# A change to a kernel

A Trainium2 kernel in raw Bass. Each change is traced through the code before it is run; then its result is given, and at the end why.

## The inputs

From the reference program:

~~~python
D_MODEL = 1024
BATCH = 1
SEQ = 1024
DEPTH = 1
DEC_BATCH = 8
DEC_SEQ = 1
PAST_LEN = 8192
PAGE_SIZE = 128
GLA_HEADS = 4
GLA_DK = 64
GLA_DV = 128
GLA_LOWRANK = 16
GLA_TAU = 16.0
GLA_CHUNK = 64
GLA_QK = GLA_HEADS * GLA_DK
GLA_V = GLA_HEADS * GLA_DV
ML_HEADS = 4
ML_D = 128
ML_CHUNK = 64
ML_W = ML_HEADS * ML_D
S5_GROUP = 16
S5_GROUPS = 32
S5_P = 64
S5_WIDTH = S5_GROUP * S5_GROUPS
MEM_LEN = 256
X_HEADS = 4
X_DH = D_MODEL // X_HEADS
D_FF = 2816
CONV_W = 3
EPS = 1e-6
NEG_BIG = -1e30
IN_SPLIT_SIZES = (GLA_QK, GLA_QK, GLA_V, GLA_V, GLA_LOWRANK,
                  ML_W, ML_W, ML_W, ML_W, ML_HEADS, ML_HEADS,
                  S5_WIDTH, D_MODEL, D_MODEL, D_MODEL)
W_IN_COLS = sum(IN_SPLIT_SIZES)
kernel_name = 'hybrid_gla_mlstm_s5_decoder_step'
~~~

The reference program's inputs, by name, type and shape:

~~~text
x_prompt: float32 [1, 1024, 1024]
x_sample: float32 [8, 1, 1024]
mem_prompt: float32 [1, 256, 1024]
cache_mem_k: float32 [1, 8, 256, 4, 256]
cache_mem_v: float32 [1, 8, 256, 4, 256]
state_gla: float32 [1, 8, 4, 64, 128]
state_mlstm_c: float32 [1, 8, 4, 128, 128]
state_mlstm_n: float32 [1, 8, 4, 128]
state_mlstm_m: float32 [1, 8, 4]
state_s5_re: float32 [1, 8, 32, 64]
state_s5_im: float32 [1, 8, 32, 64]
state_ffn_conv: float32 [1, 8, 2, 5632]
norm_mix: float32 [1, 1024]
w_in: float32 [1, 1024, 7192]
w_gla_alpha: float32 [1, 16, 256]
b_gla_alpha: float32 [1, 256]
gla_head_norm: float32 [1, 512]
b_mlstm_i: float32 [1, 4]
b_mlstm_f: float32 [1, 4]
mlstm_head_norm: float32 [1, 512]
s5_lam_re: float32 [1, 32, 64]
s5_lam_im: float32 [1, 32, 64]
s5_log_dt: float32 [1, 32]
s5_b_re: float32 [1, 32, 64, 16]
s5_b_im: float32 [1, 32, 64, 16]
s5_c_re: float32 [1, 32, 16, 64]
s5_c_im: float32 [1, 32, 16, 64]
s5_d: float32 [1, 512]
s5_w_glu: float32 [1, 512, 512]
w_branch_a: float32 [1, 512, 1024]
w_branch_b: float32 [1, 512, 1024]
w_branch_c: float32 [1, 512, 1024]
w_out: float32 [1, 1024, 1024]
norm_cross: float32 [1, 1024]
norm_mem: float32 [1, 1024]
w_cq: float32 [1, 1024, 1024]
w_ck: float32 [1, 1024, 1024]
w_cv: float32 [1, 1024, 1024]
w_co: float32 [1, 1024, 1024]
norm_ffn: float32 [1, 1024]
w_ffn_up: float32 [1, 1024, 5632]
ffn_conv_w: float32 [1, 3, 5632]
ffn_conv_b: float32 [1, 5632]
w_ffn_down: float32 [1, 2816, 1024]
norm_final: float32 [1024]
~~~

## The kernel

This version passes the check below. Parts that the changes do not touch are left out, as marked.

~~~python
import concourse.bass as bass
from concourse import mybir
from contextlib import ExitStack
import math
import numpy as np
F32 = mybir.dt.float32
F32R = mybir.dt.float32r
U8 = mybir.dt.uint8
ACT = mybir.ActivationFunctionType
ALU = mybir.AluOpType
AX = mybir.AxisListType
D = 1024
T = 1024
B = 8
N = T + B
TG, NTG = 344, 3
KT = D // 128
# ... lines 18 to 23 left out
LEVELS = 8
# ... lines 25 to 47 left out
O_XH = BASE
O_XL = O_XH + KT * N * 4
# ... lines 50 to 53 left out
O_TMP = O_WPL + N * 4
O_RB = O_TMP + 2 * N * 4
# ... lines 56 to 60 left out
ARENA = (229344 - O_ARENA) // 4
# ... lines 62 to 89 left out
def program(nc, I, O):
    ctx = ExitStack()
    with ctx:
# ... lines 93 to 98 left out
        XH = at("XH", [128, KT, N], O_XH, F32R)
        XL = at("XL", [128, KT, N], O_XL, F32R)
# ... lines 101 to 104 left out
        TMP = at("TMP", [128, 2, N], O_TMP)
        RB = at("RB", [128, N], O_RB)
# ... lines 107 to 114 left out
        CF = cst("CF", [128, 4, 128])
        IDENT, MASKNEG, ONES = (CF[:, k, :] for k in (0, 2, 3))
        LVL = cst("LVL", [128, LEVELS, 128], U8, 1)
        SC = cst("SC", [128, 64])
        GAIN = SC[:, 0:40].rearrange("p (a b) -> p a b", b=8)
        BALPHA, GLAN, MLN, S5D = SC[:, 40:42], SC[:, 42:46], SC[:, 46:50], SC[:, 50:54]
        SGN, EPSC, BIF, NSGN = SC[:, 54:55], SC[:, 55:56], SC[:, 56:57], SC[:, 57:58]
        WALPHA = cst("WALPHA", [16, 256])
        NRM = cst("NRM", [128, 16])
        UNIT, MASKR = cst("UNIT", [128, 128], F32R), cst("MASKR", [128, 128], F32R)
        PICK = cst("PICK", [128, 8], F32R)
        def area(name, shape, first, dt=F32):
            assert first + math.prod(shape[1:]) <= ARENA, (name, first + math.prod(shape[1:]), ARENA)
            return at(name, shape, O_ARENA + 4 * first, dt)
        def acc(slot):
            return ps[:, 3 * slot:3 * slot + 3, 0:TG]
        def t3(ap):
            return ap.rearrange("p (a b) -> p a b", b=TG)
        def two(k):
            return ps[:, k:k + 2, :].rearrange("p a (c i) -> p (a c) i", i=128)
        consts_in = sem("consts_in")
        w_loaded = [sem("w_loaded0"), sem("w_loaded1")]
        w_hi, w_lo = sem("w_hi"), sem("w_lo")
        acc_ready, acc_free = sem("acc_ready"), [sem("acc_free0"), sem("acc_free1")]
        sq_ready, norm_dve, norm_pe, norm_act = sem("sq_ready"), sem("norm_dve"), sem("norm_pe"), sem("norm_act")
        norm_tail, norm_rb = sem("norm_tail"), sem("norm_rb")
        xn_ready, xh_ready, xl_ready = sem("xn_ready"), sem("xh_ready"), sem("xl_ready")
        act_step, dve_step = sem("act_step"), sem("dve_step")
        block = ctx.enter_context(nc.Block())
        def evacuated(eng, groups):
            eng.wait_ge(acc_free[0], (groups + 1) // 2)
            eng.wait_ge(acc_free[1], groups // 2)
        def sp_weights(sp):
            def slab(j):
                if j >= 2:
                    sp.wait_ge(w_lo, j - 1)
                sp.dma_start(WRAW[:, j % 2], I["wslabs"][j]).then_inc(w_loaded[j % 2], 16)
            def toeplitz(q):
                sp.wait_ge(s5_zero, 2)
                sp.wait_ge(s5_act, s5_out("gk", q + 1))
                for t in range(8):
                    o_ = 16 * (7 - t)
                    sp.dma_start(TT[0:128 - o_, t, :], GK[o_:128, :]).then_inc(tt_in, 16)
            sp.dma_start(SC[:], I["sc"]).then_inc(sc_in, 16)
            first = FILL_SLAB[-1] + 5
            for j in range(first):
                if j - 4 in FILL_SLAB:
                    g = FILL_SLAB.index(j - 4)
# ... lines 163 to 168 stand in the diff
                            toeplitz(q)
            assert (N_SLABS - first) % 2 == 0 and first % 2 == 1
            with sp.Fori(0, (N_SLABS - first) // 2) as i:
                for s in range(2):
                    sp.wait_ge(w_lo, i * 2 + s + first - 1)
                    src = I["wslabs"][bass.ds(i * 2 + s + first, 1)].rearrange("a p k m -> (a p) k m")
                    sp.dma_start(WRAW[:, (s + 1) % 2], src).then_inc(w_loaded[(s + 1) % 2], 16)
        def act_hi(act, n, slot, loaded, done):
            act.wait_ge(w_loaded[slot], loaded)
            if done is not None:
                act.wait_ge(acc_ready, done)
            nc.scalar.activation(WH[:, slot], WRAW[:, slot], ACT.Copy).then_inc(w_hi, 1)
        def dve_lo(dve, n, slot):
            dve.wait_ge(w_hi, n + 1)
            nc.vector.tensor_tensor(WL[:, slot], WRAW[:, slot], WH[:, slot].bitcast(F32),
                                    ALU.subtract).then_inc(w_lo, 1)
        def split_step(pe, out, slot, xh, xl, w, k, nk):
            for t in range(len(out)):
                pe.matmul(out[t], WH[:, slot, w, :], xh(k, t), start=(k == 0), stop=False)
                pe.matmul(out[t], WH[:, slot, w, :], xl(k, t), start=False, stop=False)
            for t in range(len(out)):
                last = pe.matmul(out[t], WL[:, slot, w, :], xh(k, t), start=False, stop=(k == nk - 1))
            return last
        def split_product(pe, out, slot, xh, xl, k0, nk, step=1):
            for k in range(nk):
                last = split_step(pe, out, slot, xh, xl, k0 + k * step, k, nk)
            return last
        def xh_cols(k, t):
            return XH[:, k, t * TG:(t + 1) * TG]
        def xl_cols(k, t):
            return XL[:, k, t * TG:(t + 1) * TG]
        def banks(slot):
            return [ps[:, 3 * slot + t, 0:TG] for t in range(NTG)]
        fl_ready, fl_free, fl_stored = sem("fl_ready"), sem("fl_free"), sem("fl_stored")
        def staged(g):
            return (STAGE if g < 12 else STAGE2)[:, :]
        def filled(point):
            return sum(k for p, k in FILL[:FILL_AT[point] + 1])
        def fill_bank(g):
            return (g + 1) % 2 if g < 4 else 0
        def pe_fill(pe, point):
            done = filled(point)
            for f in range(done - FILL[FILL_AT[point]][1], done):
                g, k = divmod(f, KT)
                if k == 0:
                    pe.wait_ge(w_lo, FILL_SLAB[g] + 1)
                    if g < 2:
                        evacuated(pe, G_SU + 3 + g)
# ... lines 217 to 226 left out
                act.wait_ge(fl_ready, g + 1)
                if g:
                    act.wait_ge(fl_stored, 16 * g)
                nc.scalar.activation(t3(staged(g)), acc(fill_bank(g)), ACT.Copy, scale=FILL_SCALE[g]).then_inc(fl_free, 1)
                act_hi(act, n + 2, n % 2, 16 * (n // 2 + 2), None)
        def dve_fill(dve, point):
            for g in groups_in(point):
                dve_lo(dve, FILL_SLAB[g] + 2, FILL_SLAB[g] % 2)
        def pe_project(pe, n0, g0, count, xh=None, xl=None):
            xh, xl = xh or xh_cols, xl or xl_cols
            def one(n, free, slot, gslot):
                pe.wait_ge(w_lo, n + 1)
                pe.wait_ge(acc_free[gslot], free)
                split_product(pe, banks(gslot), slot, xh, xl, 0, KT).then_inc(acc_ready, 1)
            if count > 1:
                with pe.Fori(0, count // 2) as i:
                    for s in range(2):
                        one(i * 2 + (n0 + s), i + (g0 + s) // 2, (n0 + s) % 2, (g0 + s) % 2)
            if count % 2:
                one(n0 + count - 1, (g0 + count - 1) // 2, (n0 + count - 1) % 2, (g0 + count - 1) % 2)
        def act_project(act, n0, g0, count, dst, z0, scale=1.0):
            def one(n, g, slot, gslot, z, half):
                act.wait_ge(acc_ready, g + 1)
                nc.scalar.activation(t3(dst[:, bass.ts(z, N)]), acc(gslot), ACT.Copy,
                                     scale=scale).then_inc(acc_free[gslot], 1)
                act_hi(act, n + 2, slot, half, None)
            if count > 1:
                with act.Fori(0, count // 2) as i:
                    for s in range(2):
                        one(i * 2 + (n0 + s), i * 2 + (g0 + s), (n0 + s) % 2, (g0 + s) % 2,
                            i * 2 + (z0 + s), i * 16 + 16 * ((n0 + s) // 2 + 2))
            if count % 2:
                c = count - 1
                one(n0 + c, g0 + c, (n0 + c) % 2, (g0 + c) % 2, z0 + c, 16 * ((n0 + c) // 2 + 2))
        def dve_project(dve, n0, count):
            if count > 1:
                with dve.Fori(0, count // 2) as i:
                    for s in range(2):
                        dve_lo(dve, i * 2 + (n0 + s + 2), (n0 + s) % 2)
            if count % 2:
                dve_lo(dve, n0 + count + 1, (n0 + count - 1) % 2)
        def pe_start(pe, n0, g0, ks, xl):
            for s in range(2):
                n, g = n0 + s, g0 + s
                pe.wait_ge(w_lo, n + 1)
                pe.wait_ge(acc_free[g % 2], g // 2)
                for k in range(KT):
                    if s == 0:
                        pe.wait_ge(xl_ready, KT * ks + k + 1)
# ... lines 276 to 282 stand in the diff
                    pe.wait_ge(acc_free[(g0 + s) % 2], (g0 + s) // 2)
                if s == 0:
                    pe.wait_ge(xl_ready, KT * ks + k + 1)
                last = split_step(pe, banks((g0 + s) % 2), (n0 + s) % 2, xh_cols, xl_cols, k, k, KT)
                if k == KT - 1:
                    last.then_inc(acc_ready, 1)
        SS = GT
        def act_square(act, done, count, tile, slot, width):
            if done is not None:
                act.wait_ge(norm_dve, done)
            nc.scalar.activation(TMP[:, slot, 0:width], tile, ACT.Square).then_inc(sq_ready, 1)
        def dve_sum(dve, count, first, slot, width, before):
            dve.wait_ge(sq_ready, count + 1)
            if first:
                nc.vector.tensor_copy(SS[:, 0:width], TMP[:, slot, 0:width]).then_inc(norm_dve, 1)
            else:
                dve.wait_ge(norm_dve, before)
                nc.vector.tensor_tensor(SS[:, 0:width], SS[:, 0:width], TMP[:, slot, 0:width],
                                        ALU.add).then_inc(norm_dve, 1)
        def act_round(act, k, hi, width, tiles):
            for kt in tiles:
                act.wait_ge(xn_ready, KT * k + kt + 1)
                nc.scalar.activation(hi[:, kt, :], TMP[:, kt % 2, 0:width], ACT.Copy).then_inc(xh_ready, 1)
        def dve_norm_diag(dve, st, k, width):
            cols = 2 if width == MEM else 9
            dve.wait_ge(norm_act, 2 * k + 1)
            st.link(nc.vector.reciprocal(NRM[:, 0:cols], NRM[:, 0:cols]))
            if width == N:
                st.link(nc.vector.tensor_scalar(SS[:, T:N], IDENT[:, 120:128], NRM[:, 8:9], None, ALU.mult))
            c = min(width, T) // 128
            nc.vector.tensor_tensor(SS[:, 0:c * 128].rearrange("p (c i) -> p c i", i=128),
                                    IDENT.unsqueeze(1).to_broadcast([128, c, 128]),
                                    NRM[:, 0:c].unsqueeze(2).to_broadcast([128, c, 128]), ALU.mult).then_inc(norm_dve, 1)
            dve.wait_ge(norm_act, 2 * k + 2)
        def dve_rest(dve, k, kt, width, hi, lo):
            dve.wait_ge(xh_ready, KT * k + kt + 1)
            nc.vector.tensor_tensor(lo[:, kt, :], TMP[:, kt % 2, 0:width], hi[:, kt, :].bitcast(F32),
                                    ALU.subtract).then_inc(xl_ready, 1)
            dve.wait_ge(xl_ready, KT * k + kt + 1)
        MEMT = at("MEMT", [128, KT, MEM], O_XL + 2 * N * 4)
        MEMH = at("MEMH", [128, KT, MEM], O_XL + 6 * N * 4, F32R)
        MEML = at("MEML", [128, KT, MEM], O_XH + 6 * N * 4, F32R)
        LVLIN = at("LVLIN", [128, LEVELS, 128], O_XH + 2 * N * 4)
        sc_in, mem_half = sem("sc_in"), sem("mem_half")
        MEMK = area("MEMK", [128, KT, MEM], 0)
        MEMV = area("MEMV", [128, 2, D], 2048)
        XIN = area("XIN", [128, KT, N], ARENA - KT * N)
        mem_in, x_in, mem_kv_out = sem("mem_in"), sem("x_in"), sem("mem_kv_out")
        v_step = sem("v_step")
        def pool_load_first(pool):
# ... lines 333 to 343 stand in the diff
            act.dma_start(O["mem_v"], MEMV[:]).then_inc(mem_kv_out, 16)
        def act_load_first(act):
            act.dma_start(MEMT[:, 0:4], I["memT"][:, 0:4]).then_inc(mem_half, 16)
        def act_mem(act):
            def raised(k):
                nc.scalar.activation(MEMH[:, k, :], MEMT[:, k, :], ACT.Copy, scale=GAIN[:, 1, k:k + 1]).then_inc(xh_ready, 1)
# ... lines 350 to 357 stand in the diff
                    act.wait_ge(acc_ready, ready)
                if step is not None:
                    act.wait_ge(v_step, step)
                act_hi(act, None, n % 2, 16 * (n // 2 + 1), None)
            def values_out(f):
                for mt in range(2):
                    last = nc.scalar.activation(MEMV[:, mt, 512 * f:512 * f + 512], ps[:, 2 + 2 * f + mt, :], ACT.Copy,
                                                scale=NRM[:, 12 + mt:13 + mt])
                last.then_inc(acc_free[f], 1)
            act.wait_ge(sc_in, 16)
            act.wait_ge(mem_half, 16)
            raised(0)
            hi(0)
            for k in range(1, KT):
                if k == 4:
                    act.wait_ge(mem_in, 48)
                raised(k)
            hi(1)
            nc.scalar.activation(W(0), SPAR[:, 2, :], ACT.Exp).then_inc(s5_exp, 1)
            for k in range(4):
                square(k)
            hi(2, 1)
            for k in range(4, KT):
                square(k)
            hi(3, 2)
            act.wait_ge(s5_red, 1)
            nc.scalar.activation(W(1), W(4), ACT.Exp).then_inc(s5_exp, 1)
            nc.scalar.activation(W(2), W(5), ACT.Sin).then_inc(s5_exp, 1)
            nc.scalar.activation(W(3), W(5), ACT.Sin, scale=0.5).then_inc(s5_exp, 1)
            act.wait_ge(norm_pe, 1)
            nc.scalar.activation(NRM[:, 12:14], ps[:, 6, 0:2], ACT.Sqrt, bias=EPSC, scale=1.0 / D).then_inc(norm_act, 1)
# ... lines 389 to 414 stand in the diff
                nc.vector.scalar_tensor_tensor(out=MEML[:, k, :], in0=MEMT[:, k, :], scalar=GAIN[:, 1, k:k + 1],
                                               in1=MEMH[:, k, :].bitcast(F32), op0=ALU.mult, op1=ALU.subtract).then_inc(xl_ready, 1)
            def total(k):
                dve_sum(dve, k, k == 0, k % 2, MEM, k)
            def total_x(k):
                dve_sum(dve, KT + k, k == 0, k % 2, N, 9 + k)
            def keys_out(g):
                dve.wait_ge(acc_ready, g + 1)
                nc.vector.tensor_tensor(MEMK[:, g, :], ps[:, g % 6, 0:MEM], RB[:, 0:MEM], ALU.mult).then_inc(acc_free[g % 2], 1)
            def lo(n):
                dve_lo(dve, n, n % 2)
            def root_inverse(first, count):
                st.link(nc.vector.reciprocal(NRM[:, first:first + count], NRM[:, first:first + count]))
            def diagonals(first, count):
                return nc.vector.tensor_tensor(SS[:, 0:count * 128].rearrange("p (c i) -> p c i", i=128),
                                               IDENT.unsqueeze(1).to_broadcast([128, count, 128]),
                                               NRM[:, first:first + count].unsqueeze(2).to_broadcast([128, count, 128]),
                                               ALU.mult)
            dve.wait_ge(sc_in, 16)
            dve.wait_ge(mem_half, 16)
            rest(0)
            lo(0)
            for k in range(1, KT):
                if k == 4:
                    dve.wait_ge(mem_in, 48)
                rest(k)
            lo(1)
            for k in range(4):
                total(k)
            lo(2)
            for k in range(4, KT):
                total(k)
            lo(3)
            dve.wait_ge(norm_act, 1)
            root_inverse(12, 2)
            diagonals(12, 2).then_inc(norm_dve, 1)
            lo(4)
# ... lines 452 to 486 stand in the diff
                if g >= 6:
                    pe.wait_ge(acc_free[g % 2], (g - 6) // 2 + 1)
                for k in range(KT):
                    if g == 0:
                        pe.wait_ge(xl_ready, k + 1)
                    last = split_step(pe, [ps[:, g % 6, 0:MEM]], g % 2, lambda k, t: MEMH[:, k, :],
                                      lambda k, t: MEML[:, k, :], k, k, KT)
                last.then_inc(acc_ready, 1)
            def columns(bank, cols):
                for c, first in enumerate(cols):
                    last = pe.matmul(ps[:, bank, c:c + 1], SS[:, first:first + 128], ONES[:, 0:1], start=True, stop=True)
                last.then_inc(norm_pe, 1)
            for g in range(3):
                keys(g)
            pe.wait_ge(mem_in, 48)
            pe.wait_ge(norm_dve, 8)
            columns(6, (0, 128))
            keys(3)
            pe.wait_ge(norm_dve, 9)
            pe.matmul(ps[:, 7, 0:MEM], ONES, SS[:, 0:MEM], start=True, stop=True).then_inc(norm_pe, 1)
            for g in range(4, KT):
                keys(g)
            def wide(w, s, kk):
                return w[:, s, 4 * kk:4 * kk + 4, :].rearrange("p a m -> p (a m)")
            for f in range(2):
                pe.wait_ge(acc_free[0], 2 + f)
                pe.wait_ge(acc_free[1], 2 + f)
                for j in range(4 * f, 4 * f + 4):
                    pe.wait_ge(w_lo, SL_CV + j + 1)
                    s = j % 2
                    for kk in range(2):
                        k = 2 * (j % 4) + kk
                        for mt in range(2):
                            out = ps[:, 2 + 2 * f + mt, :]
                            c = slice(mt * 128, mt * 128 + 128)
                            pe.matmul(out, MEMH[:, k, c], wide(WH, s, kk), start=(k == 0), stop=False)
# ... lines 523 to 532 stand in the diff
                        for t in range(NTG):
                            last = pe.matmul(ps[:, t, 0:TG], ONES, SS[:, t * TG:(t + 1) * TG], start=True, stop=True)
                        last.then_inc(norm_pe, 1)
        SU = area("SU", [128, 4 * N], 0)
        SUT = SU[:, :].rearrange("p (q n) -> p q n", n=N)
        def act_mix_in(act):
            act_project(act, SL_SPECIAL, G_SPECIAL, 1, GT, 0)
            act.wait_ge(mem_kv_out, 32)
            act_project(act, SL_SU, G_SU, 4, SU, 0)
        def dve_mix_in(dve, st):
            dve_project(dve, SL_SPECIAL, 1)
            dve_project(dve, SL_SU, 4)
        def pe_mix_in(pe):
            pe_first(pe, SL_SPECIAL, G_SPECIAL, 1)
            pe_project(pe, SL_SU + 1, G_SU + 1, 3)
        pos = [4 * N]
        def nxt(name, shape):
            t = area(name, shape, pos[0])
            pos[0] += (math.prod(shape[1:]) + 7) // 8 * 8
            return t
        SPAR = nxt("SPAR", [128, 3, 32])
        USS = at("USS", [8, 8, 8, 16], O_ARENA + 4 * pos[0])
        SB, SCC = nxt("SB", [128, 2, 32, 16]), nxt("SCC", [128, 2, 32, 16])
        H0 = nxt("H0", [128, 2, 32, 8])
        BB, IBB = nxt("BB", [128, 32, 16]), nxt("IBB", [128, 32, 16])
        PW, PWD = nxt("PW", [128, 2, 32, 9]), nxt("PWD", [128, 2, 32, 8])
        WP = nxt("WP", [128, 15, 32])
        XP = nxt("XP", [128, 8, 8, 16])
        RC = (nxt("RC0", [128, 8, 128]), at("RC1", [128, 8, 128], O_RB))
        RS = (nxt("RS0", [128, 8, 128]), at("RS1", [128, 8, 128], O_ROWS))
        OT = (nxt("OT0", [128, 8, 9, 16]), nxt("OT1", [128, 8, 9, 16]))
        assert pos[0] - 1152 <= ARENA - KT * N
        USU, U = nxt("USU", [128, 8, 128]), nxt("U", [128, 8, 128])
        UG = USU[:, :, :].rearrange("p g (j c) -> p g j c", c=16)
        EP = USU
        BT1 = nxt("BT1", [128, 8, 128])
        TT, HST = nxt("TT", [128, 8, 128]), nxt("HST", [128, 8, 128])
        GK = nxt("GK", [128, 128])
        US, HN = nxt("US", [128, 8, 8]), nxt("HN", [128, 8, 8])
        SOUT, USS2 = nxt("SOUT", [128, 32, 9]), nxt("USS2", [8, 128])
        STAGE = nxt("STAGE", [128, N])
        W32 = at("W32", [128, 32, 32], O_ROWS)
        SCR = at("SCR", [128, 1024], O_WPL)
        T4 = at("T4", [128, 2, 8, 128], O_TMP)
        pool_step = sem("pool_step")
        s5_in, s5_exp, s5_red = sem("s5_in"), sem("s5_exp"), sem("s5_red")
        s5_tables = sem("s5_tables")
        s5_act = sem("s5_act")
        s5_out = counts("tok0", "tok", "decay", "gk", "u", "bt", "st", "su", "swap0", "swap", "y0", "y", "ys")
        s5_zero = sem("s5_zero")
# ... lines 583 to 587 left out
        W = lambda k: W32[:, k, :] if k < 17 else WP[:, k - 17, :]
        def pool_s5_prepare(pool, st):
            L = st.link
            tt = lambda o_, a, b_, op: L(nc.gpsimd.tensor_tensor(o_, a, b_, op))
            M, AD, SU_ = ALU.mult, ALU.add, ALU.subtract
# ... lines 593 to 605 left out
            nc.gpsimd.tensor_scalar(W(5), W(6), 3.1415925, -3.1415925, ALU.min, ALU.max).then_inc(s5_red, 1)
            pool.wait_ge(s5_red, 1)
# ... lines 608 to 628 left out
            nc.gpsimd.tensor_tensor(W(11), W(11), W(12), AD).then_inc(s5_red, 1)
            pool.wait_ge(s5_zero, 1)
# ... lines 631 to 638 left out
            pool.wait_ge(s5_in, 48)
            L(nc.gpsimd.tensor_scalar(SB[:, 1], SB[:, 1], NSGN, None, M))
            L(nc.gpsimd.tensor_scalar(SCC[:, 0], SCC[:, 0], SGN, None, M))
            L(nc.gpsimd.tensor_scalar(H0[:, 1], H0[:, 1], NSGN, None, M))
# ... lines 643 to 645 left out
            tt(BB[:, :, :], SB[:, 0], fr, M)
            tt(t5, SB[:, 1], fi, M)
            tt(BB[:, :, :], BB[:, :, :], t5, AD)
            tt(IBB[:, :, :], SB[:, 1], fr, M)
            tt(t5, SB[:, 0], fi, M)
# ... lines 651 to 665 left out
        def pool_s5_tables(pool, st, q):
            tt = lambda o_, a, b_, op: st.link(nc.gpsimd.tensor_tensor(o_, a, b_, op))
            M, AD, SU_ = ALU.mult, ALU.add, ALU.subtract
# ... lines 669 to 687 left out
            for half in range(2):
# ... lines 689 to 691 left out
                tt(ot[:, o4, :, :], SCC[:, 0, g4, :].unsqueeze(2).to_broadcast(sh9),
                   PW[:, 0, g4, :].unsqueeze(3).to_broadcast(sh9), M)
                tt(t9, SCC[:, 1, g4, :].unsqueeze(2).to_broadcast(sh9),
# ... lines 695 to 714 left out
        def act_s5(act):
            act_fill(act, "w")
            for q in range(4):
# ... lines 718 to 726 left out
                else:
                    act.wait_ge(s5_zero, 3)
# ... lines 729 to 771 left out
        def dve_s5(dve, st):
            L = st.link
            tt = lambda o_, a, b_, op: L(nc.vector.tensor_tensor(o_, a, b_, op))
            M, AD, SU_ = ALU.mult, ALU.add, ALU.subtract
            nc.vector.memset(TT[:, :, :], 0.0).then_inc(s5_zero, 1)
            nc.vector.memset(HST[:, :, 0:1], 0.0).then_inc(s5_zero, 1)
            dve.wait_ge(s5_zero, 3)
            dve_fill(dve, "w")
            for q in range(4):
# ... lines 781 to 795 left out
                nc.vector.tensor_tensor_scan(flat(EP[:, :, :]), flat(HST[:, :, :]), flat(T4[:, 0]), 0.0,
                                             ALU.mult, ALU.add).then_inc(s5_scan, 1)
# ... lines 798 to 810 left out
                h0, ih0 = H0[:, 0, gs, :], H0[:, 1, gs, :]
# ... lines 812 to 919 left out
        def act_glu(act):
            def hi(q):
                nc.scalar.activation(SUH[:, q, :], SUT[:, q, :], ACT.Copy).then_inc(glu_hi, 1)
            act.wait_ge(s5_done, 4)
            act.wait_ge(glu_in, 3)
            hi(0)
            act_fill(act, "s3g")
            hi(1)
            hi(2)
            nc.scalar.activation(SUT[:, 3, :], SUT[:, 3, :], ACT.Gelu_apprx_tanh).then_inc(glu_in, 1)
            act.wait_ge(glu_in, 4)
            hi(3)
            for m in range(4):
# ... lines 933 to 935 left out
                nc.scalar.activation(t3(TMP[:, m % 2, :]), acc((GR_GLU + m) % 2), ACT.Sigmoid).then_inc(glu_sig, 1)
# ... lines 937 to 945 left out
        def dve_glu(dve):
            dve.wait_ge(glu_in, 4)
            for m in range(4):
                dve.wait_ge(glu_sig, m + 1)
                dve.sem_inc(acc_free[(GR_GLU + m) % 2], 1)
                nc.vector.tensor_tensor(SUT[:, m, :], SUT[:, m, :], TMP[:, m % 2, :], ALU.mult).then_inc(glu_out, 1)
# ... lines 952 to 962 left out
        def act_headnorm_square(act, tiles):
            nc.scalar.activation(TMP[:, 0, 0:4 * B].rearrange("p (h b) -> p h b", b=B), tiles[:, :, T:N],
                                 ACT.Square).then_inc(hn_sq, 1)
        def act_headnorm_root(act, k):
            act.wait_ge(hn_sum, k + 1)
            nc.scalar.activation(RB[:, 0:4 * B], ps[:, 6, 0:4 * B], ACT.Sqrt, bias=EPSC, scale=1.0 / 128).then_inc(hn_rms, 1)
        def pe_headnorm(pe, k):
            pe.wait_ge(hn_sq, k + 1)
            pe.matmul(ps[:, 6, 0:4 * B], ONES, TMP[:, 0, 0:4 * B], start=True, stop=True).then_inc(hn_sum, 1)
        def dve_headnorm(dve, st, k, tiles, gain):
            dve.wait_ge(hn_rms, k + 1)
            st.link(nc.vector.reciprocal(RB[:, 0:4 * B], RB[:, 0:4 * B]))
            for h in range(4):
                o_ = tiles[:, h, T:N]
                nc.vector.scalar_tensor_tensor(out=o_, in0=o_, scalar=gain[:, h:h + 1], in1=RB[:, B * h:B * h + B],
                                               op0=ALU.mult, op1=ALU.mult).then_inc(hn_done, 1)
# ... lines 979 to 1039 left out
        def act_mlstm(act, st):
# ... lines 1041 to 1055 left out
            for h in range(4):
# ... lines 1057 to 1064 left out
                for c in range(NCH):
                    nc.scalar.activation(TMP[:, 0, chunk(c)], two(3)[:, c, :], ACT.Exp,
# ... lines 1067 to 1075 left out
                nc.scalar.activation(TMP[:, 0, 0:T].rearrange("p (c i) -> p c i", i=128), KE[:, :, :],
# ... lines 1077 to 1087 left out
        def dve_mlstm_rows(dve, st):
            L = st.link
            M, AD = ALU.mult, ALU.add
# ... lines 1091 to 1095 left out
        def dve_mlstm(dve, st):
            L = st.link
            tt = lambda o_, a, b_, op: L(nc.vector.tensor_tensor(o_, a, b_, op))
            M, AD, SU_ = ALU.mult, ALU.add, ALU.subtract
# ... lines 1100 to 1145 left out
            for h in range(4):
# ... lines 1147 to 1151 left out
                nc.vector.tensor_tensor(ST[:, :, :], c8(TMP[:, 0, 0:T]), two(5), M).then_inc(ml_dve, 1)
# ... lines 1153 to 1178 left out
                L(nc.vector.reciprocal(DEN[:, 0, :], DEN[:, 0, :]))
# ... lines 1180 to 1187 left out
                nc.vector.tensor_reduce(DEN[:, 1, :], c8(TMP[:, 0, 0:T]), AX.X, AD).then_inc(ml_dve, 1)
                dve.wait_ge(ml_rt, h + 1)
                L(nc.vector.reciprocal(DEN[:, 2, :], DEN[:, 2, :]))
# ... lines 1191 to 1200 left out
                L(nc.vector.reciprocal(RS8[:, :], RS8[:, :]))
# ... lines 1202 to 1275 left out
        def gated(m0_g, sl, base_m, func, tiles):
            def act_part(act, m):
# ... lines 1278 to 1281 left out
                nc.scalar.activation(t3(TMP[:, m % 2, :]), acc(g % 2), func).then_inc(ml_gate, 1)
                act_hi(act, n + 2, n % 2, 16 * (n // 2 + 2), None)
            def dve_part(dve, m):
                dve.wait_ge(ml_gate, base_m + m + 1)
                dve.sem_inc(acc_free[(m0_g + m) % 2], 1)
                nc.vector.tensor_tensor(tiles[:, m, :], tiles[:, m, :], TMP[:, m % 2, :], ALU.mult).then_inc(ml_y, 1)
# ... lines 1288 to 1350 left out
        def act_gla(act, st):
# ... lines 1352 to 1358 left out
            for hp in range(2):
# ... lines 1360 to 1369 left out
                for l in range(1, LEVELS):
                    act.wait_ge(gl_d, (LEVELS - 1) * hp + l)
                    q_, k_ = (QT[:, :], KTL[:, :]) if l % 2 else (TMP[:, 0, 0:T], TMP[:, 1, 0:T])
# ... lines 1373 to 1400 left out
        def dve_gla_decay(dve, st):
            L = st.link
            M, AD, SU_ = ALU.mult, ALU.add, ALU.subtract
# ... lines 1404 to 1419 left out
        def dve_gla(dve, st):
            L = st.link
            M, AD, SU_ = ALU.mult, ALU.add, ALU.subtract
# ... lines 1423 to 1441 left out
            for hp in range(2):
# ... lines 1443 to 1482 left out
                for l in range(LEVELS):
                    n = LEVELS * hp + l
                    if l + 1 < LEVELS:
                        if l + 1 >= 3:
                            dve.wait_ge(gl_p, n)
                        q_, k_ = (QT[:, :], KTL[:, :]) if (l + 1) % 2 else (TMP[:, 0, 0:T], TMP[:, 1, 0:T])
# ... lines 1489 to 1509 left out
                L(nc.vector.reciprocal(GMS[:, :], GMS[:, :]))
# ... lines 1511 to 1516 left out
        def pe_gla_decay(pe):
            pe.wait_ge(fl_free, 20)
            pe.wait_ge(ml_on, 4)
            pe.wait_ge(consts_in, 32)
            for hp in range(2):
                for t in range(NTG):
                    last = pe.matmul(banks(hp)[t], WALPHA[:, hp * 128:hp * 128 + 128], GT[0:16, t * TG:(t + 1) * TG],
# ... lines 1524 to 1528 left out
        def pe_gla(pe):
            pe.wait_ge(acc_free[1], (G_MO + 4) // 2)
            pe.wait_ge(gl_in, 48)
            for hp in range(2):
# ... lines 1533 to 1569 left out
                for l in range(LEVELS):
                    if l == 0:
                        q_, k_ = GQT[:, hp, 0:T], GKT[:, hp, 0:T]
                    else:
                        pe.wait_ge(gl_qk, 2 * ((LEVELS - 1) * hp + l))
                        q_, k_ = (QT[:, :], KTL[:, :]) if l % 2 else (TMP[:, 0, 0:T], TMP[:, 1, 0:T])
# ... lines 1576 to 1651 left out
        def act_gates(act):
# ... lines 1653 to 1655 left out
            for b in range(3):
                for p in range(4):
                    n, g = SL_GATE + 4 * b + p, G_GATE + 8 * b + 2 * p
                    for s in range(2):
# ... lines 1660 to 1663 left out
                        nc.scalar.activation(TMP[:, s, :], ZS[:, s, :], ACT.Sigmoid).then_inc(z_sig, 1)
# ... lines 1665 to 1667 left out
                    if b == 1 and p in (0, 1):
                        act.wait_ge(acc_ready, G_GATE + 8)
                        if p == 0:
                            act.dma_start(XR[:, 0:4, :], I["xT"][:, 0:4, :]).then_inc(x_again, 16)
# ... lines 1672 to 1674 left out
                    if b == 2:
                        if p == 3:
                            act.wait_ge(x_again, 16)
                            act.dma_start(XR[:, 4:8, :], I["xT"][:, 4:8, :]).then_inc(x_again, 16)
                        for m in range(2 * p, 2 * p + 2):
                            act.wait_ge(gate_slots, 16 + m + 1)
                            nc.scalar.activation(XH[:, m, :], MG[:, m, :], ACT.Copy).then_inc(xh_ready, 1)
        def dve_gates(dve):
            dve.wait_ge(gl_out, 64)
            for b in range(3):
                for p in range(4):
                    n, g = SL_GATE + 4 * b + p, G_GATE + 8 * b + 2 * p
                    for s in range(2):
                        j, slot, tmp, mg = 8 * b + 2 * p + s, (g + s) % 2, TMP[:, s, :], MG[:, 2 * p + s, :]
                        dve.wait_ge(acc_ready, g + s + 1)
                        dve.wait_ge(z_sig, j + 1)
                        nc.vector.tensor_tensor(t3(tmp if b else mg), t3(tmp), acc(slot), ALU.mult).then_inc(acc_free[slot], 1)
# ... lines 1692 to 1701 left out
                    if b == 2:
                        for m in range(2 * p, 2 * p + 2):
                            dve.wait_ge(xh_ready, KT * 2 + m + 1)
                            nc.vector.tensor_tensor(XL[:, m, :], MG[:, m, :], XH[:, m, :].bitcast(F32),
                                                    ALU.subtract).then_inc(xl_ready, 1)
        def act_split(act, ks, src, kts):
            for kt in kts:
                nc.scalar.activation(XH[:, kt, :], src[:, kt, :], ACT.Copy).then_inc(xh_ready, 1)
        def dve_split(dve, ks, src, lo):
            for kt in range(KT):
                dve.wait_ge(xh_ready, KT * ks + kt + 1)
                nc.vector.tensor_tensor(lo[:, kt, :], src[:, kt, :], XH[:, kt, :].bitcast(F32),
# ... lines 1714 to 1726 left out
        def act_next(act, n0, g0, k, ks, gain):
            for m in range(KT):
                g = g0 + m
                act.wait_ge(acc_free[g % 2], g // 2 + 1)
                nc.scalar.activation(next_hi(m), XR[:, m, :], ACT.Copy,
                                     scale=GAIN[:, gain, m:m + 1]).then_inc(xh_ready, 1)
                act_hi(act, None, (n0 + m) % 2, 16 * ((n0 + m) // 2 + 2), None)
                act_square(act, 9 * k + m - 1, None, XR[:, m, :], m % 2, N)
        def dve_next(dve, st, n0, g0, k, ks, gain, rest=None):
            st.link(nc.vector.memset(SS[:, :], 0.0))
            for m in range(KT):
# ... lines 1738 to 1745 left out
                nc.vector.scalar_tensor_tensor(out=next_lo(m), in0=x, scalar=GAIN[:, gain, m:m + 1],
                                               in1=next_hi(m).bitcast(F32), op0=ALU.mult,
# ... lines 1748 to 1750 left out
        def pe_entry(pe, n0, g0, k, ks):
            for s in range(2):
# ... lines 1753 to 1755 left out
                for kt in range(KT):
                    if s == 0:
                        pe.wait_ge(xl_ready, KT * ks + kt + 1)
                    last = split_step(pe, banks(g % 2), (n0 + s) % 2, next_hi_cols, next_lo_cols, kt, kt, KT)
                    if s == 0 and kt == 6:
# ... lines 1761 to 1765 left out
                    if s == 1 and kt == 2:
# ... lines 1767 to 1770 left out
                    if s == 1 and kt == 5:
                        pe.wait_ge(norm_act, 2 * k + 2)
                        pe.matmul(ps[:, 6, 0:B], ONES, SS[:, T:N], start=True, stop=True).then_inc(norm_tail, 1)
                last.then_inc(acc_ready, 1)
        def act_entry(act, k):
            act.wait_ge(norm_pe, 2 * k + 1)
            nc.scalar.activation(NRM[:, 0:9], ps[:, 6, 0:9], ACT.Sqrt, bias=EPSC, scale=1.0 / D).then_inc(norm_act, 1)
            act.wait_ge(norm_pe, 2 * k + 2)
            nc.scalar.activation(RB[:, 0:T].rearrange("p (a b) -> p a b", b=512), ps[:, 6:8, :],
                                 ACT.Copy).then_inc(norm_act, 1)
            act.wait_ge(norm_tail, k - 1)
            nc.scalar.activation(RB[:, T:N], ps[:, 6, 0:B], ACT.Copy).then_inc(norm_rb, 1)
# ... lines 1783 to 1832 left out
        def pe_cross(pe):
# ... lines 1834 to 1883 left out
            for t in range(8):
# ... lines 1885 to 1893 left out
                elif t == MID:
# ... lines 1895 to 1978 left out
        def dve_cross(dve, st):
# ... lines 1980 to 1984 left out
            with dve.Fori(0, KT // 2) as i:
                for s in range(2):
                    g = G_CQ + s
                    dve.wait_ge(acc_ready, i * 2 + (g + 1))
                    nc.vector.scalar_tensor_tensor(out=t3(QXF[:, bass.ts(i * 2 + s, N)]), in0=acc(g % 2),
                                                   scalar=256.0 ** -0.5, in1=t3(RB[:, :]), op0=ALU.mult,
                                                   op1=ALU.mult).then_inc(acc_free[g % 2], 1)
# ... lines 1992 to 1997 left out
            for t in range(8):
                if t == MID + 2:
                    dve.wait_ge(y_s, 1)
                    L(nc.vector.tensor_reduce(SM32[:, 2:3], ps[:, 7, 0:256], AX.X, ALU.max))
                    nc.vector.tensor_scalar(SM32[:, 0:1], SM32[:, 2:3], -1.0, None, ALU.mult).then_inc(y_max, 1)
                    dve.wait_ge(y_exp, 1)
                    L(nc.vector.reciprocal(SM32[:, 3:4], SM32[:, 1:2]))
                    nc.vector.tensor_scalar(S32[:, :], S32[:, :], SM32[:, 3:4], None, ALU.mult).then_inc(y_p, 1)
# ... lines 2006 to 2009 left out
                nc.vector.tensor_scalar(SMX[:, :, t % 2], SMX[:, :, 4 + t % 2], -1.0, None, ALU.mult).then_inc(x_max, 1)
                dve.wait_ge(x_exp, 4 * t + 4)
                L(nc.vector.reciprocal(SMX[:, :, 6 + t % 2], SMX[:, :, 2 + t % 2]))
                nc.vector.tensor_tensor(PA[t % 2][:, :, :], PA[t % 2][:, :, :],
                                        SMX[:, :, 6 + t % 2:7 + t % 2].to_broadcast([128, 4, MEM]), ALU.mult).then_inc(x_pn, 1)
# ... lines 2015 to 2103 left out
        def pe_end_spread(pe, t):
            pe.wait_ge(norm_act, 8 + 3 * t + 2)
            pe.matmul(ps[:, 7, 0:TG], ONES, SS[:, third(t)], start=True, stop=True).then_inc(norm_pe, 1)
        def act_end_root(act, t):
            act.wait_ge(norm_pe, 8 + 2 * t + 1)
            nc.scalar.activation(NRM[:, 0:3], ps[:, 6, 0:3], ACT.Sqrt, bias=EPSC, scale=1.0 / D).then_inc(norm_act, 1)
        def act_end_diag(act, t):
# ... lines 2111 to 2114 left out
            last.then_inc(norm_act, 1)
        def act_end_rows(act, t):
            act.wait_ge(norm_pe, 8 + 2 * t + 2)
            nc.scalar.activation(RB[:, third(t)], ps[:, 7, 0:TG], ACT.Copy).then_inc(norm_act, 1)
        def act_ffn(act, st):
            act_entry(act, 3)
            def silu(i, tile, k, per_t):
                act.wait_ge(f_conv, i * (per_t // 2) + ((tile + k) // 2 + 1))
                nc.scalar.activation(TMP[:, 0, :], CA[:, 1, :], ACT.Silu).then_inc(f_silu, 1)
            def product_hi(i, tile, k, buf, per_t):
                act.wait_ge(f_mul, i * (per_t // 2) + ((tile + k) // 2 + 1))
                nc.scalar.activation(HH[:, buf, k // 2, :], TMP[:, 1, :], ACT.Copy).then_inc(f_hi, 1)
# ... lines 2127 to 2163 left out
        def dve_ffn(dve, st):
            L = st.link
            M, AD = ALU.mult, ALU.add
# ... lines 2167 to 2193 left out
            def product(i, tile, k, per_t):
                dve.wait_ge(f_silu, i * (per_t // 2) + ((tile + k) // 2 + 1))
                nc.vector.tensor_tensor(TMP[:, 1, :], CA[:, 0, :], TMP[:, 0, :], M).then_inc(f_mul, 1)
            def product_lo(i, tile, k, buf, per_t):
                p = (tile + k) // 2 + 1
                dve.wait_ge(f_hi, i * (per_t // 2) + p)
                nc.vector.tensor_tensor(HL[:, buf, k // 2, :], TMP[:, 1, :], HH[:, buf, k // 2, :].bitcast(F32),
                                        ALU.subtract).then_inc(f_lo, 1)
                dve.wait_ge(f_lo, i * (per_t // 2) + p)
            def up(i, n, g, tile, c2, buf, per_n, per_g, per_t, whole):
                for k in range(4):
                    dve.wait_ge(acc_ready, i * per_g + (g + k + 1))
                    dve.wait_ge(u_slots, i * per_t + (tile + k + 1))
                    nc.vector.tensor_tensor(t3(UB[:, k % 2, 2:N + 2]), acc((g + k) % 2), t3(RB[:, :]),
# ... lines 2208 to 2217 left out
            def down(i, n, g, tile, c2, buf, per_n, per_g, per_t):
                for m in range(8):
# ... lines 2220 to 2225 left out
                    elif m == 1:
                        conv_one_back(i, c2, 3, per_t)
                    elif m == 2:
                        conv_two_back(i, c2, 3, per_t)
                    elif m == 3:
                        dve_lo(dve, i * per_n + (n + 2), n % 2)
                    elif m == 4:
                        product(i, tile, 3, per_t)
                    elif m == 5:
# ... lines 2235 to 2251 left out
            def scale(t, m):
                if m == 0:
                    dve.wait_ge(norm_act, 8 + 3 * t + 3)
                x = XR[:, m, third(t)]
                nc.vector.scalar_tensor_tensor(out=x, in0=x, scalar=GAIN[:, 4, m:m + 1], in1=RB[:, third(t)],
                                               op0=M, op1=M).then_inc(xn_ready, 1)
# ... lines 2258 to 2265 left out
            def root_inverse(t):
                dve.wait_ge(norm_act, 8 + 3 * t + 1)
                nc.vector.reciprocal(NRM[:, 0:3], NRM[:, 0:3]).then_inc(norm_tail, 1)
# ... lines 2269 to 2292 left out
        def sp_final(sp):
            for t in range(NTG):
                for k in range(0, KT, 2):
                    sp.wait_ge(xn_ready, KT * 2 + KT * t + k + 2)
                    sp.dma_start(O["y"][:, k:k + 2, third(t)], XR[:, k:k + 2, third(t)]).then_inc(y_stored, 16)
            sp.wait_ge(y_stored, 16 * 4 * NTG)
        @block.sync
        def _(sp):
            sp_weights(sp)
            sp_final(sp)
# ... lines 2303 to 2371 left out
def lay_out(x):
# ... lines 2373 to 2378 left out
    a["xT"] = feat(toks)
# ... lines 2380 to 2419 left out
    lvl = z((128, LEVELS, 128), np.float32)
    lvl[:, 0] = np.eye(128, dtype=np.float32)
    for l in range(1, LEVELS):
        h = 1 << (l - 1)
        same = (r[:, None] // (2 * h)) == (r[None, :] // (2 * h))
        lvl[:, l] = same & ((r[:, None] // h) % 2 == 0) & ((r[None, :] // h) % 2 == 1)
    a["lvl"] = lvl
# ... lines 2427 to 2440 left out
    a["walpha"] = f["w_gla_alpha"][0]
# ... lines 2442 to 2449 left out
    a["s5b"] = parts(f["s5_b_re"][0], f["s5_b_im"][0])
    a["s5c"] = parts(f["s5_c_re"][0].transpose(0, 2, 1), f["s5_c_im"][0].transpose(0, 2, 1))
    a["s5h0"] = parts(f["state_s5_re"][0].transpose(1, 2, 0), f["state_s5_im"][0].transpose(1, 2, 0))
# ... lines 2453 to 2469 left out
    I = {k: nc.dram_tensor(f"in_{k}", v.shape, mybir.dt.from_np(v.dtype), kind="ExternalInput").ap()
         for k, v in arrays.items()}
    O = {k: nc.dram_tensor(f"out_{k}", s, F32, kind="ExternalOutput").ap() for k, s in _OUT.items()}
    for k in ("yb", "yc"):
        I[k] = nc.dram_tensor(f"scratch_{k}", (128, 4, N), F32, kind="Internal").ap()
# ... lines 2475 to 2502 left out
    I, O = tensors(nc, arrays)
# ... lines 2504 to 2506 left out
~~~

## The check

Each version is built for the chip and then run in the instruction-level simulator with its race detector on. The run must end, and the outputs must be finite and agree with the reference within bounds. A version can fail by a data race, a semaphore race, a deadlock, NaN or inf, wrong values, a read of memory that it has not written, or a refusal by the build. The simulator fills memory that was never written with NaN and refuses most reads of bytes that still belong to an earlier tile. The race detector takes semaphore waits and drains, with what follows from them, as order. Queue order serves between TensorE's matmuls and transposes, except in the row-tile case below; on another engine it does not order a compute instruction's write after an earlier compute instruction's read, whatever the distance. It also counts as data races, when nothing orders them, two engines on one PSUM bank and 32-partition quadrant, reads included; two matmuls from different row tiles of one tiling mode into one bank and quadrant; and two Pool instructions in which different Q7 cores both read or both write the same 16 partitions, the cores being counted from each operand's start partition. A wait on an engine's compute instruction covers its earlier compute instructions. Most reads of SBUF or PSUM bytes last written under another tensor's name are refused, padding included.

## Change 1, to the kernel above

~~~diff
--- before.py
+++ after.py
@@ -163,6 +163,7 @@
                     sp.wait_ge(fl_free, g + 1)
                     sp.dma_start(I["spill"][g], staged(g)).then_inc(fl_stored, 16)
                 slab(j)
+                sp_behind_slab(sp, j)
                 if j - 4 in FILL_SLAB:
                     for q in range(4):
                         if FILL_SLAB.index(j - 4) + 1 == filled(f"s{q}a") // KT:
@@ -276,7 +277,8 @@
                     last = split_step(pe, banks(g % 2), n % 2, xh_cols, xl, k, k, KT)
                 last.then_inc(acc_ready, 1)
         def pe_first(pe, n0, g0, ks):
-            order = [(s, k) for s in range(2) for k in range(2)] + [(s, k) for k in range(2, KT) for s in range(2)]
+            order = [(0, 0), (0, 1), (0, 2), (1, 0), (1, 1), (0, 3), (1, 2), (0, 4),
+                     (1, 3), (0, 5), (1, 4), (0, 6), (1, 5), (0, 7), (1, 6), (1, 7)]
             for s, k in order:
                 if k == 0:
                     pe.wait_ge(w_lo, n0 + s + 1)
@@ -333,11 +335,20 @@
             pool.dma_start(MEMT[:, 4:8], I["memT"][:, 4:8]).then_inc(mem_in, 16)
             pool.dma_start(CF[:], I["cf"]).then_inc(mem_in, 16)
             pool.dma_start(SPAR[:], I["s5par"]).then_inc(mem_in, 16)
-            pool.dma_start(XIN[:], I["xT"]).then_inc(x_in, 16)
-            for dst, name in ((SB, "s5b"), (SCC, "s5c"), (H0, "s5h0")):
-                pool.dma_start(dst[:], I[name]).then_inc(s5_in, 16)
-            for dst, name in ((LVLIN, "lvl"), (WALPHA, "walpha")):
-                pool.dma_start(dst[:], I[name]).then_inc(consts_in, 16)
+        def sp_behind_slab(sp, j):
+            for k in {2: (0,), 3: (1,), 4: (2,), 5: (3,), 6: (4, 5), 7: (6, 7)}.get(j, ()):
+                if k:
+                    sp.wait_ge(x_in, 16 * k)
+                sp.dma_start(XIN[:, k, :], I["xT"][:, k, :]).then_inc(x_in, 16)
+            if j == 8:
+                sp.dma_start(SB[:], I["s5b"]).then_inc(s5_in, 16)
+            elif j == 9:
+                sp.dma_start(SCC[:], I["s5c"]).then_inc(s5_in, 16)
+            elif j == 10:
+                sp.dma_start(H0[:], I["s5h0"]).then_inc(s5_in, 16)
+                sp.dma_start(WALPHA[:], I["walpha"]).then_inc(consts_in, 16)
+            elif j == 11:
+                sp.dma_start(LVLIN[:], I["lvl"]).then_inc(consts_in, 16)
         def act_store_mem(act):
             evacuated(act, 10)
             act.dma_start(O["mem_k"], MEMK[:]).then_inc(mem_kv_out, 16)
@@ -350,8 +361,7 @@
             def square(k):
                 act_square(act, k - 1 if k >= 2 else None, k, MEMT[:, k, :], k % 2, MEM)
             def square_x(k):
-                if k == 0:
-                    act.wait_ge(x_in, 16)
+                act.wait_ge(x_in, 16 * k + 16)
                 act_square(act, 8 + k if k >= 2 else None, KT + k, XIN[:, k, :], k % 2, N)
             def hi(n, ready=None, step=None):
                 if ready is not None:
@@ -389,26 +399,29 @@
             hi(4, 3)
             act.wait_ge(norm_pe, 2)
             nc.scalar.activation(RB[:, 0:MEM], ps[:, 7, 0:MEM], ACT.Copy).then_inc(norm_act, 1)
+            square_x(0)
             for n in range(5, 10):
                 hi(n, n - 1)
-                square_x(n - 5)
-            for n in range(10, 13):
+                square_x(n - 4)
+            for n in range(10, 12):
                 hi(n, None, n - 9)
-                square_x(n - 5)
+                square_x(n - 4)
+            hi(12, None, 3)
             hi(13, 9)
             values_out(0)
-            hi(14, None, 4)
             act.wait_ge(norm_pe, 3)
             nc.scalar.activation(NRM[:, 0:9], ps[:, 6, 0:9], ACT.Sqrt, bias=EPSC, scale=1.0 / D).then_inc(norm_act, 1)
-            hi(15, None, 5)
+            hi(14, None, 4)
             act.wait_ge(norm_pe, 4)
             nc.scalar.activation(t3(RB[:, :]), acc(0), ACT.Copy).then_inc(norm_act, 1)
+            act_round(act, 1, XH, N, range(0, 1))
+            hi(15, None, 5)
+            act_round(act, 1, XH, N, range(1, 2))
             hi(16, None, 6)
-            act_round(act, 1, XH, N, range(0, 1))
+            act_round(act, 1, XH, N, range(2, 3))
             hi(17, 10)
-            act_round(act, 1, XH, N, range(1, 2))
             values_out(1)
-            act_round(act, 1, XH, N, range(2, KT))
+            act_round(act, 1, XH, N, range(3, KT))
         def dve_mem(dve, st):
             def rest(k):
                 dve.wait_ge(xh_ready, k + 1)
@@ -452,35 +465,46 @@
             dve.wait_ge(norm_act, 2)
             for g in range(4):
                 keys_out(g)
+            total_x(0)
             for n in range(5, 9):
                 lo(n)
-                total_x(n - 5)
+                total_x(n - 4)
                 keys_out(n - 1)
-            for n in range(9, 13):
+            for n in range(9, 12):
                 lo(n)
-                total_x(n - 5)
+                total_x(n - 4)
+            lo(12)
             lo(13)
-            lo(14)
             dve.sem_inc(xn_ready, KT)
             dve.wait_ge(norm_act, 3)
             root_inverse(0, 9)
             st.link(nc.vector.tensor_scalar(SS[:, T:N], IDENT[:, 120:128], NRM[:, 8:9], None, ALU.mult))
             diagonals(0, 8).then_inc(norm_dve, 1)
-            lo(15)
+            dve.wait_ge(s5_red, 2)
+            nc.vector.reciprocal(W(14), W(11)).then_inc(s5_zero, 1)
             dve.wait_ge(consts_in, 32)
             st.link(nc.vector.tensor_copy(LVL[:], LVLIN[:]))
-            dve.wait_ge(s5_red, 2)
-            nc.vector.reciprocal(W(14), W(11)).then_inc(s5_zero, 1)
+            lo(14)
+            def normed(kt):
+                nc.vector.scalar_tensor_tensor(out=TMP[:, kt % 2, :], in0=XIN[:, kt, :], scalar=GAIN[:, 0, kt:kt + 1],
+                                               in1=RB[:, :], op0=ALU.mult, op1=ALU.mult).then_inc(xn_ready, 1)
+            def rest_x(kt):
+                dve_rest(dve, 1, kt, N, XH, XL)
+            dve.wait_ge(norm_act, 4)
+            normed(0)
+            normed(1)
+            rest_x(0)
+            lo(15)
+            normed(2)
             lo(16)
-            dve.wait_ge(norm_act, 4)
-            for kt in range(KT + 1):
-                if kt < KT:
-                    nc.vector.scalar_tensor_tensor(out=TMP[:, kt % 2, :], in0=XIN[:, kt, :], scalar=GAIN[:, 0, kt:kt + 1],
-                                                   in1=RB[:, :], op0=ALU.mult, op1=ALU.mult).then_inc(xn_ready, 1)
-                if kt >= 1:
-                    dve_rest(dve, 1, kt - 1, N, XH, XL)
-                if kt == 1:
-                    lo(17)
+            rest_x(1)
+            normed(3)
+            rest_x(2)
+            lo(17)
+            for kt in range(4, KT):
+                normed(kt)
+                rest_x(kt - 1)
+            rest_x(KT - 1)
         def pe_mem(pe):
             def keys(g):
                 pe.wait_ge(w_lo, g + 1)
@@ -523,10 +547,10 @@
                             pe.matmul(out, MEMH[:, k, c], wide(WL, s, kk), start=False, stop=False)
                             last = pe.matmul(out, MEML[:, k, c], wide(WH, s, kk), start=False, stop=(k == KT - 1))
                     last.then_inc(acc_ready if j % 4 == 3 else v_step, 1)
-                    if j == 4:
+                    if j == 3:
                         pe.wait_ge(norm_dve, 17)
                         columns(6, [128 * c for c in range(8)] + [N - 128])
-                    if j == 5:
+                    if j == 4:
                         pe.wait_ge(norm_dve, 18)
                         pe.wait_ge(acc_free[0], 5)
                         pe.wait_ge(acc_free[1], 4)
~~~

### Trace

1. The diff, hunk by hunk.
 - `sp_weights` calls `sp_behind_slab(sp, j)` after each static `slab(j)`.
 - `pe_first` gets a new fixed list of (s, k); it touches both acc slots and `xl_ready`.
 - Pool loses the loads of XIN, SB, SCC, H0, LVLIN and WALPHA; SP issues them after slabs 2 to 11, with XIN in eight pieces on `x_in`.
 - `square_x(k)` waits `x_in` at 16k+16.
 - `act_mem`: squares run one slab earlier; hi(14) to hi(17) are interleaved with the root, the row copy and the rounds of tiles 0 to 2.
 - `dve_mem`: totals run one slab earlier; the reciprocal of W(11) precedes the LVL copy; lo(14) to lo(17) are interleaved with `normed` and `rest_x`.
 - `pe_mem`: `columns` moves from j == 4 to j == 3, and the row spread from j == 5 to j == 4.

2. Can a wait on `x_in` be met by a mixture of pieces? Piece k is issued after `sp.wait_ge(x_in, 16 * k)`, so only one is in flight. At j = 6, piece 4 waits 64 and piece 5 waits 80; at j = 7 the waits are 96 and 112. Reader k waits 16k+16, which only piece k completes. The Trainium skill's DMA page warns that two DMAs in flight on one semaphore can fill each other's count; here the serial issue closes it. `s5_in` (three loads, wait 48) and `consts_in` (two loads, wait 32) are waited for at their totals only.

3. Are destinations free, and do the names match? XIN, SB, SCC, H0, WALPHA and LVLIN keep their tensors; only the issuing queue changes. LVLIN starts at `O_XH + 2 * N * 4` and holds 1024 words, so it lies inside XH row 2 of 1032. MEML is in XH rows 6 and 7, MEMT in XL rows 2 and 3, MEMH in XL rows 6 and 7. XH row 2 is next written by the round of tile 2, which waits `xn_ready` 11. That comes from `normed(2)`, issued on DVE after the linked LVL copy and its `consts_in` 32 wait. The order holds.

4. Does SP stall the slabs for ever? Slab j waits `w_lo` j-1, that is lo(j-2). The additions wait only on DMAs already issued. Piece 0 follows slab 2, which needs lo(0); `square_x(0)` comes after hi(4). Pieces 6 and 7 follow slab 7, needing lo(5); `square_x(6)` comes after hi(10). LVLIN follows slab 11, needing lo(9), while DVE asks for it after lo(13). No cycle appears.

5. Squares and totals. Act gives x squares 0, then 1 to 5 for n = 5 to 9, then 6 and 7 for n = 10 and 11: eight. DVE gives total 0, then 1 to 4, then 5 to 7: eight. `norm_dve` stands at 9 after the memory diagonals, and at 17 after `total_x(7)`. `square_x(2)` waits 10, which is `total_x(0)`; `square_x(7)` waits 15, which is `total_x(5)`, issued after lo(9). Squares 0 and 1 have no such wait, but act has passed `norm_pe` 2, hence `norm_dve` 9, so every memory total has read TMP. `total_x(0)` overwrites SS after `norm_act` 2, hence after the PE row matmul read it.

6. Is each weight slot reused only after PE has read it? hi(10), hi(11) and hi(12) wait `v_step` 1, 2 and 3, from j = 0, 1 and 2. hi(13) waits `acc_ready` 9, from j = 3. hi(14), hi(15) and hi(16) wait `v_step` 4, 5 and 6, from j = 4, 5 and 6, since j = 3 goes to `acc_ready`. hi(17) waits 10, from j = 7. Every guard names slab n-2. lo(n) waits `w_hi` n+1 and inherits it.

7. The moved norm: does j = 3 block? It needs lo(11). `norm_dve` 17 comes from `total_x(7)`, just after lo(11), which needs `square_x(7)`, after hi(11) with `v_step` 2. No j = 3 result is needed, and `norm_pe` becomes 3. Act meanwhile runs hi(12), hi(13), `values_out(0)`, then the root, giving `norm_act` 3. DVE, after lo(13), inverts, writes the diagonals into SS and reaches 18. PE runs j = 4 with lo(12), then waits 18, `acc_free[0]` 5 (four even keys plus `values_out(0)`) and `acc_free[1]` 4 (odd keys). All these are upstream.

8. Banks for the row spread: it writes banks 0, 1 and 2. Keys 6 and 7 used banks 0 and 1 and are covered by the counts of four; bank 2 held the first values group and is covered by the fifth. The second values group is in banks 4 and 5, so it can stay open from j = 4. Column sums go to bank 6, whose former reader, the memory root, precedes `norm_act` 1 and thus `norm_dve` 17. Act's overwrite of RB follows `norm_pe` 4, hence `norm_dve` 18, later than every `keys_out`. The PSUM page of the Trainium skill asks for guards per bank and quadrant; the counts give them.

9. The interleaved tail on act and DVE by hand. Act: hi(14), row copy (`norm_act` 4), round 0, hi(15), round 1, hi(16), round 2, hi(17), `values_out(1)`, rounds 3 to 7. DVE: lo(14), normed 0 and 1, rest 0, lo(15), normed 2, lo(16), rest 1, normed 3, rest 2, lo(17), then normed 4, rest 3 and onward.
 - Round 0 needs normed 0, which needs `norm_act` 4: available.
 - hi(15) needs j = 5, which needs lo(13); hi(16) needs j = 6, which needs lo(14), issued before the normed tiles.
 - Round 2 needs normed 2, ahead of lo(16).
 - hi(17) needs j = 7, which needs lo(15): passed.
 The chain advances throughout. Early waiting on `s5_red` 2 depends on Pool's printed order, where that increment comes before both its `s5_zero` and `s5_in` waits; lines 608 to 628 are left out.

10. TMP and overlays in that tail. normed(2) overwrites slot 0 after `rest_x(0)`, which waited `xh_ready` 9 and its own `xl_ready` 9, so act's read and DVE's read are both finished. normed(3) follows rest 1, normed(4) rest 2, and the last, normed(7), follows rest 5. normed 0 and 1 follow `norm_act` 4, which covers all totals. `xn_ready` is lifted to 8 by `sem_inc` after lo(13), so round kt waits 9+kt correctly. XH rows 6 and 7 replace MEML after hi(17) saw `acc_ready` 10; XL rows 6 and 7 replace MEMH after lo(17). XL rows 2 and 3 replace MEMT, whose readers ended before the memory totals.

11. `pe_first`: the list holds k = 0 to 7 in rising order for each s, sixteen pairs. Every (1, k) follows (0, k), so the `xl_ready` wait made only for s = 0 covers both. (1, 0) waits `w_lo` for lo(17) after (0, 2) waited for rest 2; DVE issues lo(17) right after rest 2 without needing PE's new products. Slot 1 waits for `values_out(1)`, which act issues after hi(17). The flags still start at k = 0 and stop at k = 7.

12. Pool's later reuse of O_RB and of the XIN space has its guards in left-out lines; nothing printed shows a guard broken. The riskiest new access is the round of tile 2 over LVLIN, closed by `normed(2)` standing behind `st.link(nc.vector.tensor_copy(LVL[:], LVLIN[:]))`. The next riskiest, TMP reuse, is closed by the waits in `dve_rest`. No fault follows from the printed lines, so the forecast is a pass, with some doubt left for the hidden Pool waits.

Verdict before the run: it passes the check (chance of passing: 84 in 100).

### Result

The version passed the check.

## Why change 1 passed

A near version read memory that it had not written, or went out of bounds:

~~~text
RuntimeError: Attempt to read data for sbuf tensor LVLIN_71 (id: 28) accessed memory that's potentially conflicting with
  - XH_49 (line 96, 
~~~

From that version to this one:

~~~diff
--- before.py
+++ after.py
@@ -483,4 +483,6 @@
             dve.wait_ge(s5_red, 2)
             nc.vector.reciprocal(W(14), W(11)).then_inc(s5_zero, 1)
+            dve.wait_ge(consts_in, 32)
+            st.link(nc.vector.tensor_copy(LVL[:], LVLIN[:]))
             lo(14)
             def normed(kt):
@@ -504,6 +506,4 @@
                 rest_x(kt - 1)
             rest_x(KT - 1)
-            dve.wait_ge(consts_in, 32)
-            st.link(nc.vector.tensor_copy(LVL[:], LVLIN[:]))
         def pe_mem(pe):
             def keys(g):
~~~

The place most easily broken is LVLIN. `LVLIN = at("LVLIN", [128, LEVELS, 128], O_XH + 2 * N * 4)` holds 1024 words, inside XH row 2, which is 1032 words long. The change moves its load to SP behind slab 11 and starts act's rounds earlier, among hi(14) to hi(17). `act_round(act, 1, XH, N, range(2, 3))` rewrites row 2 under the name XH. DVE must therefore have read LVLIN before that write.

The line that keeps it right is `st.link(nc.vector.tensor_copy(LVL[:], LVLIN[:]))` behind `dve.wait_ge(consts_in, 32)` and ahead of `lo(14)`. Round 2 waits `xn_ready` 11: the eight from `dve.sem_inc(xn_ready, KT)` plus `normed(0)` to `normed(2)`. `normed(2)` comes after the linked copy on DVE.

The near version differs in these two lines alone: they stood after `rest_x(KT - 1)`, which waits `xh_ready` 16, so all eight rounds, row 2 among them, had already run. Its message says that the read of LVLIN touches memory conflicting with XH. The rule, given with the check, is that most reads of bytes last written under another tensor's name are refused; the overlap itself is in the code. Losing the mask data this way on a chip is not run.

The trace in hindsight. Step 3 decided it, and step 12 named the round of tile 2 over LVLIN as the riskiest access, closed by that copy; the near version's message confirms that choice.

One statement is false. Step 10 says of MEMT that its "readers ended before the memory totals". `square(k)` reads MEMT and, for k of 2 or more, waits `norm_dve` k-1, so `square(7)` runs only after `total(5)`. The readers end before the last total, `total(7)`; that still precedes the writes of XL rows 2 and 3.

Step 9 leaned on left-out Pool lines for `s5_red`, and step 12 on left-out guards for O_RB and the XIN space. The result settles both doubts in the simulator.

To carry over. When a staging buffer shares bytes with a tensor whose writes are moved earlier, check that the staging buffer's last reader is ordered before the semaphore increment that releases the write to that very row.
